# A change to a kernel

A Trainium2 kernel in Tile. Each change is traced through the code before it is run; then its result is given, and at the end why.

## The inputs

From the reference program:

~~~python
D_MODEL = 1024
BATCH = 1
SEQ = 1024
DEPTH = 2
N_MIXERS = 2
CONV_WIDTH = 31
POOL_WINDOWS = (2, 4, 8, 16)
N_POOL_GROUPS = len(POOL_WINDOWS)
POOL_GROUP_DIM = D_MODEL // N_POOL_GROUPS
D_FF = ((8 * D_MODEL // 3 + 255) // 256) * 256
N_ADA = 6
EPS = 1e-6
N_CONV_LAYERS = (DEPTH + 1) // 2
N_POOL_LAYERS = DEPTH // 2
kernel_name = "hybrid_conformer_conv_multiscale_pool_trunk"
_drawn_inputs = setup_inputs
def setup_inputs(seed: int = 0) -> dict:
    key = jax.random.key(seed)
    ks = iter(jax.random.split(key, 32))
    D, F = D_MODEL, D_FF
    nrm = lambda shape, s: jax.random.normal(next(ks), shape, jnp.float32) * s
    return {
        "x": nrm((BATCH, SEQ, D), 1.0),
        "c": nrm((BATCH, D), 1.0),
        "ada_w": nrm((DEPTH, D, N_ADA * D), 0.5 * D ** -0.5),
        "ada_b": nrm((DEPTH, N_ADA * D), 0.01),
        "norm_mix_g": 1.0 + nrm((DEPTH, D), 0.02),
        "norm_ffn_g": 1.0 + nrm((DEPTH, D), 0.02),
        "conv_w1": nrm((N_CONV_LAYERS, D, 2 * D), D ** -0.5),
        "conv_b1": nrm((N_CONV_LAYERS, 2 * D), 0.01),
        "conv_wdw": nrm((N_CONV_LAYERS, CONV_WIDTH, D), CONV_WIDTH ** -0.5),
        "conv_bdw": nrm((N_CONV_LAYERS, D), 0.01),
        "conv_ln_g": 1.0 + nrm((N_CONV_LAYERS, D), 0.02),
        "conv_ln_b": nrm((N_CONV_LAYERS, D), 0.01),
        "conv_w2": nrm((N_CONV_LAYERS, D, D), D ** -0.5),
        "conv_b2": nrm((N_CONV_LAYERS, D), 0.01),
        "pool_w": nrm((N_POOL_LAYERS, N_POOL_GROUPS, POOL_GROUP_DIM, POOL_GROUP_DIM), POOL_GROUP_DIM ** -0.5),
        "pool_ls": 1.0 + nrm((N_POOL_LAYERS, D), 0.02),
        "ffn_w_gate": nrm((DEPTH, D, F), D ** -0.5),
        "ffn_w_up": nrm((DEPTH, D, F), D ** -0.5),
        "ffn_w_down": nrm((DEPTH, F, D), F ** -0.5),
        "final_g": 1.0 + nrm((D,), 0.02),
    }
def setup_inputs(seed=0):
    import zlib
    import numpy as np
    out = dict(_drawn_inputs(seed))
    spreads = {}
    factors = {'ada_b': 2.817,
     'norm_mix_g': 3.078,
     'norm_ffn_g': 2.879,
     'conv_b1': 8.0,
     'conv_bdw': 5.308,
     'conv_ln_g': 3.871,
     'conv_ln_b': 8.0,
     'conv_b2': 5.964,
     'pool_ls': 4.758,
     'final_g': 2.836}
    for name, (base, spread) in spreads.items():
        noise = np.random.default_rng([zlib.crc32(name.encode()), seed]).standard_normal(out[name].shape)
        drawn = base * np.exp(spread * noise) if base else spread * noise
        out[name] = __import__('jax').numpy.asarray(drawn.astype(out[name].dtype))
    for name, factor in factors.items():
        out[name] = (out[name] * factor).astype(out[name].dtype)
    return out
~~~

## The kernel

This version passes the check below. Parts that the changes do not touch are left out, as marked.

~~~python
import math
from contextlib import ExitStack, contextmanager
import concourse.bass as bass
import concourse.tile as tile
from concourse import mybir
from concourse.masks import make_identity
from concourse._compat import with_exitstack
F32 = mybir.dt.float32
F32R = mybir.dt.float32r
I32 = mybir.dt.int32
AF = mybir.ActivationFunctionType
ALU = mybir.AluOpType
MUL, ADD, SUB = ALU.mult, ALU.add, ALU.subtract
P = 128
D = 1024
S = 1024
KT = D // P
F = 2816
NF = F // P
DEPTH = 2
CW = 31
HALO = CW - 1
WINDOWS = (2, 4, 8, 16)
PHALO = max(WINDOWS) - 1
EPS = 1e-6
CHUNKS = ((0, 512), (512, 512))
CENTRED = (0, 2, 3, 1, 5, 6, 4, 7)
ENDS = ((0, 256), (256, 256))
GROUP = 2
W_BUFS = 9
RAW_BUFS = 4
ADA_BUFS = 2
BANKS = 6
HOLD = 1
FIRST = 4
SHARED = (5, 6)
HOLD_LN = 0
PHASED = (7,)
PH = 4
SHIFTS = 8
PHTAPS = 29
PHLEN = 135
OUT_B = 3
LOAD = {"load": 6.0, "late": 15.0, "settle": 8.0, "slow": 18.0, "next": 4.0}
AHEAD = 4
STRETCH = 1.35
LATER = 300
WARM = (22, 10, 6)
EARLY_X = 4
PREPARED = 120
PLAIN = 4
UNTIL = (16, 16, 20)
OUT_AT = 6
DELAY = {"stats": 2.75, "spread": 1.5}
DELAY_BEHIND = {"stats": 8, "spread": 4}
_COLS = {}
_n = 0
for _name, _w in (
    ("ada_b", DEPTH * 6 * KT), ("norm_mix_g", DEPTH * KT), ("norm_ffn_g", DEPTH * KT),
    ("conv_b1", 2 * KT), ("conv_bdw", KT), ("conv_ln_g", KT), ("conv_ln_b", KT), ("conv_b2", KT),
    ("c", KT), ("pool_ls", KT), ("final_g", KT), ("conv_wdw", CW * KT),
):
    _COLS[_name] = _n
    _n += _w
NVEC = _n
class Chunk:
    def __init__(self, i):
        self.i = i
        self.t0, self.n = CHUNKS[i]
        self.width = HALO + self.n
PRICES = {
# ... lines 72 to 76 left out
    def __init__(self, eng, key, clock, prices, order):
        self.eng, self.key, self.clock, self.prices, self.order = eng, key, clock, prices, order
        self.spent = 0.0
    def price(self, name, n, scalars=0):
        fixed, each, scalar = self.prices.get(name, self.prices[""])
        return fixed + n * each + scalars * scalar
    def __getattr__(self, name):
        def issue(out, *args, **kw):
            n = math.prod(out.shape[1:])
            scalars = sum(1 for a in (*args, *kw.values()) if n > 1 and hasattr(a, "shape") and a.shape[-1] == 1)
            cost = self.price(name, n, scalars)
            self.clock[self.key] = max(self.clock[self.key], self.clock["PE"]) + cost
            self.spent += cost
            self.last = self.order(getattr(self.eng, name)(out, *args, **kw))
            return self.last
        return issue
@with_exitstack
def trunk(ctx, tc, xT, c, vec, ada, adan, w1, w2, wgu, wdn, wpl, wph, out):
# ... lines 95 to 97 left out
    V_ = Engine(nc.vector, "V", clock, PRICES["V"], lambda i: order(i))
    G_ = Engine(nc.gpsimd, "G", clock, PRICES["G"], lambda i: order(i))
    S_ = Engine(nc.scalar, "S", clock, PRICES["S"], lambda i: order(i))
# ... lines 101 to 104 left out
    def matmul(out, lhsT, rhs, start, stop, **kw):
        n = out.shape[-1]
        clock["PE"] += n / 2400 * (1 if rhs.dtype == F32R else 4) + 0.0025
        last_mm[0] = nc.tensor.matmul(out, lhsT, rhs, start=start, stop=stop, **kw).ins.name
    def order(ins):
        if behind[0] and last_mm[0] is not None:
            tc.add_manual_dep(ins.ins, last_mm[0], edge, reason="behind the products")
        return ins
    class Dma:
        def dma_start(self, *a):
            return order(nc.sync.dma_start(*a))
    sync = Dma()
    last_load = [None]
    def load_next(dst, src):
        d = nc.sync.dma_start(dst, src)
        if last_load[0] is not None:
            tc.add_manual_dep(d.ins, last_load[0], edge, reason="loads in order")
        last_load[0] = d.ins.name
    def either(n):
        now = clock["PE"]
        v, g = (max(clock[e], now) + engines[e].price("tensor_tensor", n) for e in "VG")
        return V_ if v <= g else G_
    cst = ctx.enter_context(tc.tile_pool(name="cst", bufs=1))
    slots = ctx.enter_context(tc.tile_pool(name="slots", bufs=2 * KT))
    wts = ctx.enter_context(tc.tile_pool(name="wts", bufs=W_BUFS))
    raws = ctx.enter_context(tc.tile_pool(name="raws", bufs=RAW_BUFS))
    tmp = ctx.enter_context(tc.tile_pool(name="tmp", bufs=2))
    ps = ctx.enter_context(tc.tile_pool(name="ps", bufs=BANKS, space=bass.MemoryType.PSUM))
    uid = [0]
    def nm(s):
        uid[0] += 1
        return f"{s}_{uid[0]}"
# ... lines 137 to 140 left out
    def step(t, e):
        behind[0] = not t.urgent
        before = {k: engines[k].spent for k in "VG"}
        with tc.high_priority(offset=0 if t.urgent else -LATER):
            moved = t.step(e)
        behind[0] = False
        for k in "VG":
            clock[k] += (stretch[0] - 1) * (engines[k].spent - before[k])
        return moved
    def pace(ahead=AHEAD):
        for t in [t for t in tasks if t.urgent or getattr(t, "free", False)]:
            while step(t, "V"):
                pass
        moved = True
        while moved and tasks:
            moved = False
            for e in "VG":
                if clock[e] < clock["PE"] + ahead:
                    moved = any(step(t, e) for t in list(tasks)) or moved
    def finish(*these):
        forced[0] = True
        for t in these:
            while not t.done:
                e = "V" if clock["V"] <= clock["G"] else "G"
                o = "VG"[e == "V"]
                if not any(step(q, e) for q in [t] + tasks) and not any(step(q, o) for q in [t] + tasks):
                    raise RuntimeError("nothing moves")
                clock["PE"] = max(clock["PE"], min(clock["V"], clock["G"]))
        forced[0] = False
    class Task:
        def __init__(self, gen, urgent=False, at=None):
            self.gen, self.done, self.urgent, self.until, self.mark = gen, False, urgent, 0.0, None
            tasks.insert(0 if urgent else len(tasks) if at is None else at, self)
        def step(self, e):
            if e != "V" or self.done or clock["PE"] < self.until and not forced[0]:
                return False
            try:
                if self.mark is None:
                    self.mark = clock["PE"] - V_.spent
                said = next(self.gen)
                if said == "wait":
                    return False
# ... lines 183 to 192 left out
    TMPW = max(n for _, n in CHUNKS)
    def slot(ch, name, dt=F32R):
        return slots.tile([P, ch.n], dt, tag=f"s{ch.i}", name=nm(name))
    def wslot(ch, name, dt=F32):
        return slots.tile([P, ch.width], dt, tag=f"u{ch.i}", name=nm(name), bufs=KT)
    def bank(name):
        return ps.tile([P, 512], F32, tag="mm", name=nm(name))
    def spare_bank(name):
        return ps.tile([P, 512], F32, tag="ca", name=nm(name), bufs=2)
    alt = [0]
    def output(name, spread):
        if spread:
            alt[0] += 1
            if alt[0] % 4 == 0:
                return spare_bank(name)
        return bank(name)
    def temp(n, name="t", bufs=0):
        t = tmp.tile([P, TMPW], F32, tag=name if bufs else "t", name=nm(name), bufs=bufs or 4)
        return t[:, :n]
    def window(n, name):
        t = tmp.tile([P, PHALO + TMPW], F32, tag="win", name=nm(name), bufs=3)
        return t[:, :n]
    cact = cst.tile([P, D], F32, name="cact")
    vecs = cst.tile([P, NVEC], F32, name="vecs")
    x = [[cst.tile([P, ch.n], F32, name=f"x_{ch.i}_{k}") for k in range(KT)] for ch in chunks]
    for k in range(KT):
        load_next(x[0][k], xT[:, k, 0 : A.n])
    crow = raws.tile([P, D], F32, tag="raw", name="crow")[0:1]
    nc.scalar.dma_start(crow, c)
    ones = cst.tile([P, P], F32, name="ones")
    V_.memset(ones, 1.0 / D)
    S_.activation(tmp.tile([P, 16], F32, tag="col0", name="first_act", bufs=1)[:, 0:1], ones[:, 0:1], AF.Silu)
    ident = cst.tile([P, P], F32, name="ident")
    make_identity(nc, ident)
    recip = cst.tile([P, PHALO], F32, name="recip")
    for t in range(PHALO):
        G_.memset(recip[:, t : t + 1], 1.0 / (t + 1))
    ccols = cst.tile([P, KT, 32], F32, name="ccols")
    quarters = cst.tile([P, 4], F32, name="quarters")
# ... lines 232 to 235 left out
    def V(name, j, n=1):
        b = _COLS[name] + j
        return vecs[:, b : b + n]
    mod = cst.tile([P, DEPTH * 6 * KT], F32, name="mod")
    gains = cst.tile([P, 4, DEPTH * KT], F32, name="gains")
    scale_m, scale_f, gate_m, gate_f = (gains[:, i] for i in range(4))
    uhalo = cst.tile([P, KT, HALO], F32, name="uhalo")
    phalo = uhalo[:, :, :PHALO]
    st = {}
    def ada_dot(w, l, j, k):
        b = (l * 6 + j) * KT + k
        V_.scalar_tensor_tensor(w, w, 1.0, cact, op0=MUL, op1=MUL, accum_out=mod[:, b : b + 1])
    def ada_load(src):
        w = raws.tile([P, D], F32, tag="ada", name=nm("adaw"), bufs=ADA_BUFS)
        sync.dma_start(w, src)
        return w
    def ada_task(l, js):
        def gen():
            todo = [(j, k) for j in js for k in range(KT)]
            ws = [ada_load(ada[(l * 6 + j) * KT + k]) for j, k in todo[:ADA_BUFS]]
            for i, (j, k) in enumerate(todo):
                yield "next" if lax[0] else "slow"
                ada_dot(ws.pop(0), l, j, k)
                if i + ADA_BUFS < len(todo):
                    j2, k2 = todo[i + ADA_BUFS]
                    ws.append(ada_load(ada[(l * 6 + j2) * KT + k2]))
                if k == KT - 1:
                    ada_post(l, j, 0, KT, G_)
                    ada_done.add((l, j))
        return Task(gen(), False, 0)
    ada_done = set()
    def ada_post(l, j, k, n, eng):
        b = (l * 6 + j) * KT + k
        m = mod[:, b : b + n]
        eng.tensor_tensor(m, m, V("ada_b", b, n), op=ADD)
        ada_gains(l, j, k, n, eng)
# ... lines 272 to 285 left out
    Q = D // 4
    def ada_columns(js):
        todo = [(j, k) for j in js for k in range(KT)]
        src = lambda j, k: adan[k, :, (j - 2) * D : (j - 1) * D]
        ws = [ada_load(src(*t)) for t in todo[:ADA_BUFS]]
        rows, done = None, iter(())
        for i, (j, k) in enumerate(todo):
            if i % ADA_BUFS == 0:
                yield "load" if i else "late"
                next(done, None)
                if k == 0:
                    acc = bank("ada")
                if rows is not None:
                    done, rows = columns_done(j - 1, rows, acc[:, Q : Q + KT]), None
                    next(done)
            w = ws.pop(0)
            for g in range(4):
                matmul(acc[32 * g : 32 * g + 32, :Q], ccols[:, k, :], w[:, g * Q : g * Q + Q], start=k == 0, stop=k == KT - 1)
            clock["PE"] -= 1.3
            if i % ADA_BUFS == ADA_BUFS - 1:
                ws += [ada_load(src(*t)) for t in todo[i + 1 : i + 1 + ADA_BUFS]]
            if k == KT - 1:
                rows = tmp.tile([P, Q], F32, tag="rows", name=nm("rows"), bufs=1)
                S_.copy(rows, acc[:, :Q])
        held_back.append((j, rows))
    held_back = []
    def columns_done(j, rows, cols):
        for h in range(2):
            matmul(cols[:, 4 * h : 4 * h + 4], rows[:, h * P : h * P + P], quarters, start=True, stop=True)
        yield
        m = mod[:, j * KT : (j + 1) * KT]
        V_.tensor_tensor(m.rearrange("p (q h) -> p q h", h=2), cols[:, :KT].rearrange("p (h q) -> p q h", h=2),
                         V("ada_b", j * KT, KT).rearrange("p (q h) -> p q h", h=2), op=ADD)
        ada_gains(0, j, 0, KT, G_)
        ada_done.add((0, j))
    def shift(l, j, k):
        b = (l * 6 + j) * KT + k
        return mod[:, b : b + 1]
    def load_weight(src, n=D, load=nc.sync.dma_start, summed=False, low=None):
        raw = raws.tile([P, D], F32, tag="raw", name=nm("raw"))[:, :n]
        as_src = lambda t: t if len(src.shape) == 2 else t.rearrange("p (a b) -> p a b", a=src.shape[1])
        load(as_src(raw), src)
        hi, lo = (wts.tile([P, D], F32R, tag="w", name=nm("w"))[:, :n] for _ in range(2))
# ... lines 329 to 334 left out
        (low or either(n)).tensor_tensor(lo, raw, hi.bitcast(F32), op=SUB)
        return hi, lo
    def products(out, wt, k, act, first, last, o=0, n=None):
        wk = slice(k * P, (k + 1) * P)
        for i, (wp, a) in enumerate(((0, 0), (0, 1), (1, 0))):
            cols = act[a][:, o : o + n] if n else act[a]
            matmul(out, wt[wp][:, wk], cols, start=first and i == 0, stop=last and i == 2)
    def rsqrt(v, y, t):
        V_.tensor_scalar(y.bitcast(I32), v.bitcast(I32), 1, None, op0=ALU.logical_shift_right)
        V_.tensor_scalar(y.bitcast(I32), y.bitcast(I32), -1, 0x5F3759DF, op0=MUL, op1=ADD)
        yield
        for _ in range(3):
            V_.tensor_tensor(t, v, y, op=MUL)
            yield
            V_.scalar_tensor_tensor(t, t, -0.5, y, op0=MUL, op1=MUL)
            yield
            V_.scalar_tensor_tensor(y, t, 1.5, y, op0=ADD, op1=MUL)
            yield
    def mean_rsqrt(acc, n, keep=False, tag="col1"):
        count = n // P
        yield "stats"
        b = bank("var")
        for i in range(count):
            matmul(b[:, i : i + 1], acc[:, i * P : (i + 1) * P], ones[:, 0:1], start=True, stop=True)
        v, t = b[:, :count], b[:, 16 : 16 + count]
        V_.tensor_scalar(v, v, EPS, None, op0=ADD)
        col = tmp.tile([P, 16], F32, tag=tag, name=nm("col"), bufs=1)[:, :count]
        yield from rsqrt(v, col, t)
        yield "spread"
        r = spare_bank("rstd") if "taps_done" in st else bank("rstd")
        for i in range(count):
            matmul(r[:, i * P : (i + 1) * P], col[:, i : i + 1].broadcast_to([P, P]), ident, start=True, stop=True)
# ... lines 367 to 369 left out
        held = temp(n, "ny", 2)
        S_.copy(held, r)
        return held
    class Squares:
        def __init__(self, ch, psum=False):
            self.ch, self.acc, self.psum = ch, None, psum
        def add(self, k):
            ch = self.ch
            if self.acc is None:
                self.acc = bank("acc") if self.psum else temp(ch.n, "acc", 2)
                S_.activation(self.acc, x[ch.i][k], AF.Square)
            else:
                sq = temp(ch.n)
                S_.activation(sq, x[ch.i][k], AF.Square)
                was = self.acc
                if self.psum and k == KT - 1:
                    self.acc = temp(ch.n, "acc", 2)
                V_.tensor_tensor(self.acc, was, sq, op=ADD)
    def sum_sq(srcs, n):
        acc = None
        for s in srcs:
            if acc is None:
                acc = temp(n, "acc", 2)
                S_.activation(acc, s, AF.Square)
            else:
                sq = temp(n)
                S_.activation(sq, s, AF.Square)
                V_.tensor_tensor(acc, acc, sq, op=ADD)
            yield
        return acc
    def xsub(ch, k, o, n):
        return x[ch.i][k][:, o : o + n]
    def rms(ch, keep=False):
        acc = yield from sum_sq(x[ch.i], ch.n)
        return (yield from mean_rsqrt(acc, ch.n, keep))
    def now(gen):
        while True:
            try:
                next(gen)
            except StopIteration as e:
                return e.value
    def modulated(ch, l, ffn, h, rstd, k):
        lk = l * KT + k
        t = temp(ch.n)
        sc = (scale_f if ffn else scale_m)[:, lk : lk + 1]
        sh = shift(l, 3 if ffn else 0, k)
        V_.scalar_tensor_tensor(t, x[ch.i][k], sc, rstd, op0=MUL, op1=MUL)
        hi, lo = h[k]
        S_.activation(hi, t, AF.Identity, bias=sh)
        V_.scalar_tensor_tensor(lo, t, sh, hi.bitcast(F32), op0=ADD, op1=SUB)
    def norm(ch, l, ffn, key, keep=False, squares=None):
        h = [(slot(ch, "hhi"), slot(ch, "hlo")) for _ in range(KT)]
        st[key] = h
        if squares is not None:
            rstd = yield from mean_rsqrt(squares.acc, ch.n, keep)
        else:
            rstd = yield from rms(ch, keep)
        for k in range(KT):
            modulated(ch, l, ffn, h, rstd, k)
            yield
    units = []
    reserve = [0]
    def unit(emit, *weights):
        units.append((weights, emit))
    class Own:
        def __init__(self, src):
            self.src = src
    def own(unit_):
        return unit_[0], tuple(Own(w) for w in unit_[1])
    def run_units(cap, early):
# ... lines 440 to 444 left out
        def ahead():
            held = sum(cost(w) for w in loaded) + used[0] + reserve[0]
            while queue and (held + cost(queue[0]) <= cap or not loaded or isinstance(queue[0], Pair) and all(
                    isinstance(w, Pair) and w.made is not None for w in loaded)):
                w = queue.pop(0)
                held += cost(w)
                if isinstance(w, Own):
                    loaded.append(load_weight(w.src, low=V_))
                else:
                    loaded.append(w.load() if isinstance(w, Pair) else load_weight(w, summed=True))
                if len(loaded) > 1:
                    break
        st["ahead"] = ahead
        for ws, emit in units:
            took = [0]
            def take():
                ahead()
                w = loaded.pop(0)
                took[0] += cost(w)
                used[0] += cost(w)
                return w
# ... lines 466 to 469 left out
    def conv_u(ch, p):
        u = st["u", ch.i, p] = wslot(ch, "u")
        if ch.i == 0:
            G_.memset(u[:, :HALO], 0.0)
        else:
            G_.tensor_copy(u[:, :HALO], uhalo[:, p, :])
        return u
    def conv_glu(ch, p, ba, bg):
        u = st["u", ch.i, p]
        sg = temp(ch.n)
        S_.activation(sg, bg, AF.Sigmoid, bias=V("conv_b1", KT + p))
        V_.scalar_tensor_tensor(u[:, HALO:], ba, V("conv_b1", p), sg, op0=ADD, op1=MUL)
        if ch.i == 0:
            G_.tensor_copy(uhalo[:, p, :], u[:, ch.n : ch.n + HALO])
    def conv_in(*todo):
        def emit(take):
            got = {}
            for each in todo:
                if each is None:
                    finish(T["norm_b"])
                    continue
                if callable(each):
                    each()
                    continue
                ch, p = each
                conv_u(ch, p)
                wts = got.setdefault(p, [])
                b = [bank("a"), bank("g")]
                for i in range(2):
                    if len(wts) == i:
                        wts.append(take())
                    for k in range(KT):
                        products(b[i], wts[i], k, st["h", ch.i][k], k == 0, k == KT - 1)
                        if k % 4 == 3:
                            pace()
                conv_glu(ch, p, *b)
                if ch.i == 0 and p not in PHASED:
                    T["taps", 0, p] = Taps(A, p)
        tiles = list(dict.fromkeys(e[1] for e in todo if isinstance(e, tuple)))
        unit(emit, *[w1[p, i] for p in tiles for i in range(2)])
    class Taps:
        def __init__(self, ch, p):
            self.ch, self.p, self.done, self.urgent = ch, p, False, False
            self.next, self.acc, self.part, self.busy = 0, None, None, 0
            tasks.append(self)
        def step(self, e):
# ... lines 516 to 519 left out
            if self.done:
                return False
            if self.next < CW - 1:
                if e == "V" and self.acc is None and sum(isinstance(t, Taps) and t.acc is not None for t in tasks) >= 2:
                    return False
                if e == "G":
                    if self.acc is None and self.part is None and sum(isinstance(t, Taps) and t.part is not None for t in tasks) >= 2:
                        return False
                    if self.next >= CW - 3:
                        return False
                j = self.next
                self.next += 1
                if e == "V":
                    src = u[:, j : j + n]
# ... lines 534 to 561 left out
    class Phased:
        def __init__(self, i):
            self.i, self.p = i, PHASED[i]
        def load(self):
            self.w = []
            for g in range(PH):
                for h in range(2):
                    t = slot(A, "wph", F32)
                    nc.sync.dma_start(t, wph[self.i, g][:, h * 512 : h * 512 + 512])
                    self.w += [t[:, m * P : m * P + P] for m in range(SHIFTS // 2)]
        def forward(self):
            u = st["u", 0, self.p][:, : PH * PHLEN].rearrange("p (s q) -> p q s", q=PH)
            self.u = []
            for h in range(2):
                b = bank("ph")
                for i in range(2):
                    g = 2 * h + i
# ... lines 579 to 584 left out
        def conv(self):
            b = bank("pc")
            for g in range(PH):
                for a in range(SHIFTS):
                    matmul(b[:, g * P : g * P + P], self.w[g * SHIFTS + a], self.u[g][:, a : a + P], start=a == 0, stop=a == SHIFTS - 1)
                pace()
            self.y = slot(A, "yph", F32)
            S_.copy(self.y, b)
        def back(self):
            b = bank("pz")
            cols = b.rearrange("p (s q) -> p q s", q=PH)
            for q in range(PH):
# ... lines 597 to 608 left out
    def centred(vs, mean, n):
        held = temp(n, "ny", 2)
        S_.copy(held, mean)
        for k in range(KT):
            if k % 3 == 1:
                G_.tensor_tensor(vs[k], vs[k], held, op=SUB)
            else:
                V_.tensor_tensor(vs[k], vs[k], mean, op=SUB)
        yield
    def silu_in_order(vs, rstd, hv, n):
        last = [None]
        def chained():
            if last[0] is not None:
                tc.add_manual_dep(V_.last.ins, last[0], edge, reason="as the products take them")
            last[0] = V_.last.ins.name
        def scaled(k):
            V_.tensor_tensor(vs[k], vs[k], rstd, op=MUL)
            chained()
            sw = temp(n)
            S_.activation(sw, vs[k], AF.Silu, bias=V("conv_ln_b", k), scale=V("conv_ln_g", k))
            return sw
        ahead = [scaled(0), scaled(1)]
        for k in range(KT):
            sw = ahead.pop(0)
            hi, lo = hv[k]
            if k % 2 == 0:
# ... lines 635 to 646 left out
    def layer_norm_silu(ch):
        n = ch.n
        vs = [st["u", ch.i, k][:, HALO:] for k in range(KT)]
        acc = temp(n, "acc", 2)
        for k in range(1, KT):
            while not (st["taps", ch.i][k - 1] and st["taps", ch.i][k]):
                yield "wait"
            V_.tensor_tensor(acc, vs[0] if k == 1 else acc, vs[k], op=ADD)
            yield
        yield "stats"
        b = bank("mean")
        matmul(b, ones, acc, start=True, stop=True)
        if ch.i == 0:
            yield from centred(vs, b, n)
        else:
            for k in range(KT):
                V_.tensor_tensor(vs[k], vs[k], b, op=SUB)
                yield
        acc = yield from sum_sq([vs[k] for k in CENTRED], n)
        rstd = yield from mean_rsqrt(acc, n)
        S_.activation(tmp.tile([P, 16], F32, tag="col0", name=nm("col"), bufs=1)[:, 0:1], acc[:, 0:1], AF.Silu)
        hv = [(slot(ch, "vhi"), slot(ch, "vlo")) for _ in range(KT)]
        if ch.i == 0:
            yield from silu_in_order(vs, rstd, hv, n)
            st["v", ch.i] = hv
            return
        for k in range(KT):
            V_.tensor_tensor(vs[k], vs[k], rstd, op=MUL)
            sw = temp(n)
            S_.activation(sw, vs[k], AF.Silu, bias=V("conv_ln_b", k), scale=V("conv_ln_g", k))
            hi, lo = hv[k]
            S_.copy(hi, sw)
            either(n).tensor_tensor(lo, sw, hi.bitcast(F32), op=SUB)
            yield
        st["v", ch.i] = hv
    def conv_out(ch, squares, then=None):
        def done(d, b):
            t = temp(ch.n)
            S_.activation(t, b, AF.Identity, bias=V("conv_b2", d))
            xs = x[ch.i][d]
            V_.scalar_tensor_tensor(xs, t, gate_m[:, d : d + 1], xs, op0=MUL, op1=ADD)
            squares.add(d)
        def emit_of(ds):
            def emit(take):
                wts = [take() for _ in ds]
                bs = [bank("y") for _ in ds]
                for k in range(KT):
                    for wt, b in zip(wts, bs):
                        products(b, wt, k, st["v", ch.i][k], k == 0, k == KT - 1)
                    if len(ds) > 1:
                        pace()
                for d, b in zip(ds, bs):
                    done(d, b)
            return emit
        for ds in [(0, 1, 2), *((d,) for d in range(3, KT))]:
            unit(emit_of(ds), *[w2[d] for d in ds])
            if then is not None and len(ds) > 1:
                unit(then)
    def pool_h(ch, l):
        hp = st["hp", ch.i] = [wslot(ch, "hp") for _ in range(KT)]
        for k in range(KT):
            if ch.i == 0:
                G_.memset(hp[k][:, :PHALO], 0.0)
            else:
                G_.tensor_copy(hp[k][:, :PHALO], phalo[:, k, :])
        n = ch.n
        rstd = yield from st.pop(("spread", ch.i))
        for k in range(KT):
            lk = l * KT + k
            t = temp(n)
            V_.scalar_tensor_tensor(t, x[ch.i][k], scale_m[:, lk : lk + 1], rstd, op0=MUL, op1=MUL)
            S_.activation(hp[k][:, PHALO : PHALO + n], t, AF.Identity, bias=shift(l, 0, k))
            yield
        if ch.i == 0:
            for k in range(KT):
                G_.tensor_copy(phalo[:, k, :], hp[k][:, ch.n : ch.n + PHALO])
    def pool_mixed(ch, k):
        w = WINDOWS[k // (KT // len(WINDOWS))]
        h = st["hp", ch.i][k]
        n = ch.n
        end = PHALO + n
        bufs = [window(end, "win") for _ in range(2 if w > 2 else 1)]
        cur, have, i = h, 1, 0
        while have < w:
# ... lines 731 to 746 left out
    def pool_out(ch, l, pair):
        def emit(take):
            wt = take()
            for gi in range(2):
                g = pair * 2 + gi
                for m in range(2):
                    d = g * 2 + m
                    b = output("y", True)
                    for kk in range(2):
                        products(b, wt, (gi * 2 + kk) * 2 + m, st["mx", ch.i, g * 2 + kk], kk == 0, kk == 1)
                    update(ch, d, b, gate_m, l)
                pace()
        unit(emit, wpl[pair])
    def update(ch, d, b, gate, l):
        xs = x[ch.i][d]
        V_.scalar_tensor_tensor(xs, b, gate[:, l * KT + d : l * KT + d + 1], xs, op0=MUL, op1=ADD)
# ... lines 763 to 786 left out
    def ffn_p2(ch, l, fs, pick):
        def emit(take):
            wd = [take() for _ in fs]
            gs = [st.pop(("g", ch.i, f)) for f in fs]
            step_ = 1 if pick or fs[-1] != NF - 1 else 4
            for d0 in range(0, KT, step_):
                ds = range(d0, d0 + step_)
                bs = [output("dn", pick) for _ in ds]
                for i, (g, wt) in enumerate(zip(gs, wd)):
                    for d, b in zip(ds, bs):
                        products(b, wt, d, g, i == 0, i == len(gs) - 1)
                for d, b in zip(ds, bs):
                    update(ch, d, b, gate_f, l)
                pace()
        return emit, tuple(wdn[l, f] for f in fs)
    def ffn(ch, l, pick, at_end=False, start=0, pend=None):
        us = []
        ends = [NF - n for n in range(0, NF - start, GROUP)][::-1]
        for f0, f1 in zip([start] + ends, ends):
            fs = list(range(f0, f1))
            for i, f in enumerate(fs):
                us.append(ffn_p1(ch, l, f, pick, l == 0 and f == 0))
                if i == (len(fs) - 1 if fs[-1] == NF - 1 else 0) and pend is not None:
                    us.append(pend)
            last = at_end and fs[-1] == NF - 1
            pend = ending(ch, l, fs) if last else ffn_p2(ch, l, fs, pick)
        us.append(pend)
        return us
    H = 256
    QUAD = D // 2
    LEFT, RIGHT = slice(0, H), slice(H, 2 * H)
    FRONT, BACK = slice(0, QUAD), slice(QUAD, D)
# ... lines 819 to 844 left out
    class Pair:
        def __init__(self, ch, l, f, which):
            self.ch, self.l, self.f, self.which, self.made = ch, l, f, which, None
        def load(self):
            self.raws, self.srcs = [], []
            for i in range(2):
                raw = raws.tile([P, D], F32, tag="raw", name=nm("raw"))
                src = wgu[self.l, self.f + i, self.which]
                nc.sync.dma_start(raw, src)
                self.raws.append(raw)
                self.srcs.append(src)
            return self
        def prepare(self):
# ... lines 858 to 861 left out
            def halves(src, hi, lo):
                S_.copy(hi, src)
                V_.tensor_tensor(lo, src, f32(hi), op=SUB)
                return hi, lo
            def fresh():
                t = wts.tile([P, D], F32R, tag="w", name=nm("w"))
                return t[:, FRONT], t[:, BACK]
            def summed(src):
                return halves(src, *(wslot(other, n, F32R)[:, :QUAD] for n in ("shi", "slo")))
# ... lines 871 to 888 left out
    def low_by_dma(raw, hi, lo, src):
        S_.copy(hi, raw)
        S_.activation(lo, raw, AF.Copy, scale=-1.0)
        order(nc.gpsimd.dma_start(lo, src, accum_op=ADD))
        clock["G"] = max(clock["G"], clock["PE"]) + 1.0
    def quad(out, w, acts, first):
        for k, act in enumerate(acts):
            cols = slice(k * P, (k + 1) * P)
            for i, (wp, a) in enumerate(((0, 0), (0, 1), (1, 0))):
                matmul(out, w[wp][:, cols], act[a], start=first and k + i == 0, stop=k == len(acts) - 1 and i == 2, skip_group_check=True)
    class Downs:
        def __init__(self, ch, l, fs, dps):
            self.ch, self.l, self.fs, self.dps = ch, l, fs, dps
            self.todo = [d for dp in dps for d in (2 * dp, 2 * dp + 1)]
            self.tiles, self.raw = {}, None
        def fetch(self):
            if self.raw is None:
                self.raw = raws.tile([P, D], F32, tag="raw", name=nm("raw")).rearrange("p (f d) -> p f d", f=2)
                src = wdn[self.l, self.fs[0] : self.fs[0] + 2].rearrange("f p d -> p f d")[:, :, self.dps[0] * 2 * P : (self.dps[1] + 1) * 2 * P]
                nc.sync.dma_start(self.raw, src)
        def load(self, dp):
            if dp in self.tiles or dp not in self.dps:
                return
            self.fetch()
            i = self.dps.index(dp)
            raw = self.raw[:, :, i * 2 * P : (i + 1) * 2 * P]
            wt = wts.tile([P, D], F32R, tag="w", name=nm("w")).rearrange("p (s f d) -> p s f d", s=2, f=2)
            with tc.high_priority(offset=-PREPARED):
                S_.copy(wt[:, 0], raw)
                V_.tensor_tensor(wt[:, 1], raw, f32(wt[:, 0]), op=SUB)
            self.tiles[dp] = wt
        def slot(self):
            d = self.todo.pop(0)
            self.load(d // 2)
            wt = self.tiles[d // 2]
# ... lines 924 to 932 left out
    def ffn_pair(ch, l, me, following, downs, later):
        def emit(take):
# ... lines 935 to 945 left out
            def down():
                if downs is not None and downs.todo:
                    downs.slot()
            if downs is not None:
                downs.load(downs.dps[0])
            if later is not None:
                later.fetch()
            a, e = bank(name), bank(name)
            left, right = e[:, LEFT], e[:, RIGHT]
            r, q = temp(ch.n), temp(ch.n)
# ... lines 956 to 997 left out
    def alone(downs):
        def emit(take):
            while downs.todo:
                downs.slot()
            reserve[0] = 0
        return emit, ()
    def ffn_mixed(ch, l, until, at_end=False):
        before = []
        for f in range(0, PLAIN, 2):
            before += [ffn_p1(ch, l, f, True, False), ffn_p1(ch, l, f + 1, True, False)]
            if f:
                before.insert(-1, own(ffn_p2(ch, l, [f - 2, f - 1], True)))
        mates = [Pair(ch, l, f, which) for f in range(PLAIN, until, 2) for which in range(2)]
        mine, theirs = [None] * len(mates), []
        for i, f in enumerate(range(PLAIN - 2, until - 2, 2)):
            first, second = Downs(ch, l, (f, f + 1), (0, 1)), Downs(ch, l, (f, f + 1), (2, 3))
            for at, d in ((2 * i + 1, first), (2 * i + 2, second)):
                if at < len(mates):
                    mine[at] = d
                else:
                    theirs.append(d)
        last, = theirs
        before.insert(-1, (lambda take: mine[1].fetch(), ()))
        paired = [(lambda take: mates[0].prepare(), ())]
        for i, me in enumerate(mates):
            if i + 1 == len(mates):
                paired.append((lambda take: reserve.__setitem__(0, 2), ()))
            paired.append(ffn_pair(ch, l, me, mates[i + 1] if i + 1 < len(mates) else None, mine[i], (mine + [last])[i + 1]))
        paired.append((lambda take: last.load(last.dps[1]), ()))
        rest = ffn(ch, l, True, at_end, until, ffn_p2(ch, l, [until - 2, until - 1], True))
        rest[1:1] = [alone(last)]
        if not at_end:
            rest[4] = own(rest[4])
        return before, paired, rest
    def ending(ch, l, fs):
        def scaled(k, o, n, rstd, eng):
            xs = xsub(ch, k, o, n)
            eng.tensor_tensor(xs, xs, rstd, op=MUL)
            (nc.scalar if k % 2 else nc.sync).dma_start(out[:, k, ch.t0 + o : ch.t0 + o + n], xs)
        def normed(o, n, acc, last):
            steps = mean_rsqrt(acc, n, not last)
            for said in steps:
                if said in ("stats", "spread"):
                    yield
                if said == "spread":
                    break
            for k in range(KT):
                S_.activation(xsub(ch, k, o, n), xsub(ch, k, o, n), AF.Copy, scale=V("final_g", k))
            r = now(steps)
            if last:
                held = temp(n, "ny", 2)
                S_.copy(held, r)
            for k in range(KT):
                if k % 3 == 2 or not last:
                    scaled(k, o, n, held if last else r, G_)
                else:
                    scaled(k, o, n, r, V_)
                if not last and k % 2:
                    yield
        def emit(take):
            wd = [take() for _ in fs]
            gs = [st.pop(("g", ch.i, f)) for f in fs]
            behind_it = iter(())
            for s, (o, n) in enumerate(ENDS):
                acc = temp(n, "acc", 2)
                banks = {}
                for d in range(KT):
                    if d % 2 == 0:
                        banks = {q: bank("dn") for q in (d, d + 1)}
                        for i, (g, wt) in enumerate(zip(gs, wd)):
                            for q, b in banks.items():
                                products(b[:, :n], wt, q, g, i == 0, i == len(gs) - 1, o, n)
                    b = banks[d]
                    xs = xsub(ch, d, o, n)
                    V_.scalar_tensor_tensor(xs, b[:, :n], gate_f[:, l * KT + d : l * KT + d + 1], xs, op0=MUL, op1=ADD)
                    sq = temp(n) if d else acc
                    S_.activation(sq, xs, AF.Square)
                    if d:
                        V_.tensor_tensor(acc, acc, sq, op=ADD)
                    if d == 3 or d >= 6:
                        next(behind_it, None)
                    pace()
                for _ in behind_it:
                    pass
                behind_it = normed(o, n, acc, s == len(ENDS) - 1)
                next(behind_it)
            for _ in behind_it:
                pass
        return emit, tuple(wdn[l, f] for f in fs)
    def final(ch):
        acc = yield from sum_sq(x[ch.i], ch.n)
        rstd = yield from mean_rsqrt(acc, ch.n, True)
        for k in range(KT):
            xs = x[ch.i][k]
            V_.scalar_tensor_tensor(xs, xs, V("final_g", k), rstd, op0=MUL, op1=MUL)
            nc.sync.dma_start(out[:, k, ch.t0 : ch.t0 + ch.n], xs)
            yield
    spread_c = [bank("c") for _ in range(2)]
    for h in range(2):
        matmul(spread_c[h], ones[0:1, :], crow[:, h * 512 : h * 512 + 512], start=True, stop=True)
    idle = spare_bank("idle")
    def warm(count):
        for _ in range(count):
            matmul(idle[:, :P], ones, ones, start=True, stop=True)
# ... lines 1102 to 1112 left out
    for h in range(2):
        S_.activation(cact[:, h * 512 : h * 512 + 512], spread_c[h], AF.Silu, scale=float(D))
        tc.add_manual_dep(S_.last.ins, squared, edge, reason="behind the squares")
    load_next(vecs, vec)
    S_.activation(ccols[:, :, 0], V("c", 0, KT), AF.Silu)
    scale_b = cst.tile([P, KT], F32, name="scale_b")
    G_.tensor_scalar(scale_b, V("ada_b", KT, KT), 1.0, None, op0=ADD)
    G_.tensor_tensor(scale_b, scale_b, V("norm_mix_g", 0, KT), op=MUL)
    ada_m = ada.rearrange("(l j k) p d -> l k p j d", l=DEPTH, j=6)
    w1k = w1[0:FIRST].rearrange("a b p (k m) -> k p (a b) m", k=KT)
    def ada_pair(k):
        w = [wts.tile([P, D], F32, tag="w", name=nm("adaw")) for _ in range(2)]
        for j in (1, 0):
            load_next(w[j], ada_m[0, k][:, j, :])
        return w
    def behind_that(name, reason):
        tc.add_manual_dep(V_.last.ins, name, edge, reason=reason)
        return V_.last.ins.name
    def gain_of(k):
        S_.activation(scale_m[:, k : k + 1], mod[:, KT + k : KT + k + 1], AF.Identity, bias=scale_b[:, k : k + 1], scale=V("norm_mix_g", k))
    warm(WARM[0])
    b = bank("var")
    count = A.n // P
    for i in range(count):
# ... lines 1137 to 1139 left out
    at = behind_that(summed, "while the tensor engine sums")
# ... lines 1141 to 1143 left out
    at = behind_that(at, "in order")
    col = tmp.tile([P, 16], F32, tag="col1", name=nm("col"), bufs=1)[:, :count]
    now(rsqrt(v, col, t))
    rooted = V_.last.ins.name
    warm(WARM[1])
    r = bank("rstd")
    for i in range(count):
        matmul(r[:, i * P : (i + 1) * P], col[:, i : i + 1].broadcast_to([P, P]), ident, start=True, stop=True)
    warm(WARM[2])
    rstd_a = temp(A.n, "ny", 2)
    h_a = st["h", 0] = [(slot(A, "hhi"), slot(A, "hlo")) for _ in range(KT)]
    fb = [bank("first") for _ in range(BANKS)] + [spare_bank("first") for _ in range(2 * FIRST - BANKS)]
    for k in range(KT + 1):
        if 0 < k < KT:
# ... lines 1158 to 1169 left out
        if k < KT:
# ... lines 1171 to 1185 left out
            else:
                first_hi = S_.last.ins.name
                raw = raws.tile([P, D], F32, tag="raw", name=nm("raw"))
                load_next(raw.rearrange("p (a b) -> p a b", a=2 * FIRST), w1k[0])
                wt = [wts.tile([P, D], F32R, tag="w", name=nm("w")) for _ in range(2)]
                S_.copy(wt[0], raw)
                S_.copy(rstd_a, r)
                tc.add_manual_dep(S_.last.ins, first_hi, edge, reason="the first tile reads the bank")
# ... lines 1194 to 1202 left out
        for k in range(EARLY_X + i, KT, 2):
            load_next(x[1][k], xT[:, k, B.t0 : B.t0 + B.n])
    for p in range(FIRST):
        conv_u(A, p)
        conv_glu(A, p, fb[2 * p], fb[2 * p + 1])
    st["taps", 0], st["taps", 1] = [False] * KT, [False] * KT
    T = {}
    def put(name, gen, urgent=False):
        def emit(take):
            T[name] = Task(gen(), urgent)
        unit(emit)
    def need(*names):
        unit(lambda take: finish(*(T[n] for n in names)))
    def taps(ch, *ps):
        def emit(take):
            for p in ps:
                T["taps", ch.i, p] = Taps(ch, p)
        unit(emit)
    def ada_need(*names):
        def emit(take):
            while not all(n in ada_done for n in names):
                forced[0] = True
                t = T["ada", names[0][0]]
                e = "V"
                if not step(t, e):
                    raise RuntimeError("nothing moves")
            forced[0] = False
        unit(emit)
    def ada_first(take):
        T["ada", 0] = Task(ada_columns((2, 3, 4, 5)), False, 0)
        T["ada", 0].free = True
    unit(ada_first)
    def norm_first():
        squares = Squares(B, True)
        for k in range(KT):
            squares.add(k)
            yield
        yield "settle"
        yield from norm(B, 0, False, ("h", 1), squares=squares)
    unit(lambda take: T.__setitem__("norm_b", Task(norm_first(), True)))
    taps(A, *range(FIRST))
    for p in range(FIRST, SHARED[0]):
        conv_in((A, p))
    ph = Phased(0)
    conv_in(*[(A, p) for p in SHARED], None, *[(B, p) for p in SHARED])
    conv_in((A, KT - 1), ph.load, (B, KT - 1), ph.forward)
    put("ln_a", lambda: layer_norm_silu(A), True)
    rest = list(range(SHARED[0]))
    for p in rest[: len(rest) - HOLD - HOLD_LN]:
        conv_in((B, p))
        if p < 2:
            unit(lambda take, piece=(ph.conv, ph.back)[p]: piece())
    unit(lambda take: finish(T["ada", 0]))
    unit(lambda take: finish(*(T["taps", 0, p] for p in range(KT) if p not in PHASED)))
    for p in rest[len(rest) - HOLD - HOLD_LN : len(rest) - HOLD]:
        conv_in((B, p))
    need("ln_a")
    sq_a = Squares(A)
    conv_out(A, sq_a, lambda take: [now(columns_done(*g, bank("adac"))) for g in held_back])
    unit(lambda take: T.__setitem__("norm_a", Task(norm(A, 0, True, ("h", 0), squares=sq_a), True)))
    for p in rest[len(rest) - HOLD :]:
        conv_in((B, p))
    need("norm_a")
    unit(lambda take: stretch.__setitem__(0, STRETCH))
    unit(lambda take: T.__setitem__(("ada", 1), ada_task(1, range(6))))
    taps(B, *range(KT))
    put("ln_b", lambda: layer_norm_silu(B))
    fa = ffn(A, 0, False)
    for i, (e, ws) in enumerate(fa):
        if i == len(fa) - OUT_B:
            need("ln_b")
            sq_b = Squares(B)
            conv_out(B, sq_b)
            unit(lambda take: T.__setitem__("norm_bf", Task(norm(B, 0, True, ("h", 1), squares=sq_b), True)))
        unit(e, *ws)
    need("norm_bf")
    unit(lambda take: stretch.__setitem__(0, 1.0))
    def pool_stats(ch):
        acc = yield from sum_sq(x[ch.i], ch.n)
        steps = st["spread", ch.i] = mean_rsqrt(acc, ch.n, True, "col2")
        for said in steps:
            if said == "spread":
                break
            yield said
    def pool(ch):
        st["mx"] = True
        yield from pool_h(ch, 1)
        for k in range(KT):
            yield from pool_mixed(ch, k)
    unit(lambda take: (lax.__setitem__(0, True), st.__setitem__("taps_done", True)))
    def add(us):
        for e, ws in us:
            unit(e, *ws)
    def pooled(us, ch, out_at):
        if ch.i == 0:
            ada_need((1, 0), (1, 1), (1, 2))
        put(("pool", ch.i), lambda: pool(ch))
        for i, (e, ws) in enumerate(us):
            if i == out_at:
                need(("pool", ch.i))
                for q in range(2):
                    pool_out(ch, 1, q)
                if ch.i == 0:
                    ada_need((1, 3), (1, 4), (1, 5))
                put(("nf", ch.i), lambda: norm(ch, 1, True, ("hn", ch.i), True))
            unit(e, *ws)
        need(("nf", ch.i))
        unit(lambda take: st.__setitem__(("h", ch.i), st["hn", ch.i]))
    def paired(ch, us):
        need(("T", ch.i))
        add(us)
    before, pairs, rest = ffn_mixed(B, 0, UNTIL[0])
    put(("T", 1), lambda: combined(B))
    add(before[:2])
# ... lines 1317 to 1319 left out
    paired(B, pairs)
    pooled(rest[:-1], A, OUT_AT)
    before, pairs, rest_a = ffn_mixed(A, 1, UNTIL[1])
    add(before[:1] + rest[-1:])
    put(("T", 0), lambda: combined(A))
    add(before[1:2])
# ... lines 1326 to 1329 left out
    pooled(rest_a[:-1], B, OUT_AT)
    before, pairs, rest = ffn_mixed(B, 1, UNTIL[2], True)
    add(before[:1] + rest_a[-1:])
    put(("T", 1), lambda: combined(B))
    add(before[1:])
    put("final_a", lambda: final(A))
    paired(B, pairs)
    add(rest)
    run_units(W_BUFS, early)
def kernel(x, c, ada_w, ada_b, norm_mix_g, norm_ffn_g, conv_w1, conv_b1, conv_wdw, conv_bdw, conv_ln_g,
# ... lines 1340 to 1343 left out
    A = lambda a: np.ascontiguousarray(np.asarray(a))
# ... lines 1345 to 1347 left out
    def tiles(w, f):
        w = np.asarray(w)
        return w.reshape(w.shape[0] // P, P, f, P).transpose(2, 1, 0, 3).reshape(f, P, -1)
# ... lines 1351 to 1361 left out
    arrays = {
        "xT": A(np.asarray(x)[0].T.reshape(KT, P, S).transpose(1, 0, 2)),
        "c": A(c),
        "vec": A(vec.T),
        "ada": A(np.asarray(ada_w).transpose(0, 2, 1).reshape(DEPTH * 6 * KT, P, D)),
        "adan": A(np.asarray(ada_w)[0, :, 2 * D :].reshape(KT, P, 4 * D)),
        "w1": A(np.stack([t1[:KT], t1[KT:]], axis=1)),
# ... lines 1369 to 1376 left out
    for name, a in arrays.items():
        feed[f"in_{name}_dram"] = a
        args.append(nc.dram_tensor(f"in_{name}_dram", a.shape, mybir.dt.from_np(a.dtype), kind="ExternalInput").ap())
    args.append(nc.dram_tensor("out_0_dram", (P, KT, S), F32, kind="ExternalOutput").ap())
# ... lines 1381 to 1386 left out
~~~

## The check

Each version is built for the chip and then run in the instruction-level simulator with its race detector on. The run must end, and the outputs must be finite and agree with the reference within bounds. A version can fail by a data race, a semaphore race, a deadlock, NaN or inf, wrong values, a read of memory that it has not written, or a refusal by the build. The simulator fills memory that was never written with NaN and refuses most reads of bytes that still belong to an earlier tile. Tile gives a tile its slot at its first write; tiles of one tag take their slots in the order in which the code first writes them, while other ready work may be reordered; a deadlock over slots is found when the kernel is built.

## Change 1, to the kernel above

~~~diff
--- before.py
+++ after.py
@@ -31,10 +31,10 @@
 RAW_BUFS = 4
 ADA_BUFS = 2
 BANKS = 6
-HOLD = 1
+HOLD = 0
 FIRST = 4
 SHARED = (5, 6)
-HOLD_LN = 0
+HOLD_LN = 1
 PHASED = (7,)
 PH = 4
 SHIFTS = 8
@@ -698,7 +698,8 @@
                 for d, b in zip(ds, bs):
                     done(d, b)
             return emit
-        for ds in [(0, 1, 2), *((d,) for d in range(3, KT))]:
+        n = 2 if ch.i else 3
+        for ds in [range(n), *((d,) for d in range(n, KT))]:
             unit(emit_of(ds), *[w2[d] for d in ds])
             if then is not None and len(ds) > 1:
                 unit(then)
@@ -1027,7 +1028,8 @@
         rest = ffn(ch, l, True, at_end, until, ffn_p2(ch, l, [until - 2, until - 1], True))
         rest[1:1] = [alone(last)]
         if not at_end:
-            rest[4] = own(rest[4])
+            for i in (4, 5, -1):
+                rest[i] = own(rest[i])
         return before, paired, rest
     def ending(ch, l, fs):
         def scaled(k, o, n, rstd, eng):
@@ -1229,7 +1231,7 @@
             forced[0] = False
         unit(emit)
     def ada_first(take):
-        T["ada", 0] = Task(ada_columns((2, 3, 4, 5)), False, 0)
+        T["ada", 0] = Task(ada_columns((2, 3, 4)), False, 0)
         T["ada", 0].free = True
     unit(ada_first)
     def norm_first():
@@ -1258,13 +1260,20 @@
         conv_in((B, p))
     need("ln_a")
     sq_a = Squares(A)
-    conv_out(A, sq_a, lambda take: [now(columns_done(*g, bank("adac"))) for g in held_back])
+    gates = ada_columns((5,))
+    def spread_held(take):
+        now(columns_done(*held_back.pop(), bank("adac")))
+    def gates_ahead(take):
+        spread_held(take)
+        next(gates)
+    conv_out(A, sq_a, gates_ahead)
+    unit(lambda take: next(gates))
     unit(lambda take: T.__setitem__("norm_a", Task(norm(A, 0, True, ("h", 0), squares=sq_a), True)))
     for p in rest[len(rest) - HOLD :]:
         conv_in((B, p))
     need("norm_a")
+    unit(lambda take: next(gates))
     unit(lambda take: stretch.__setitem__(0, STRETCH))
-    unit(lambda take: T.__setitem__(("ada", 1), ada_task(1, range(6))))
     taps(B, *range(KT))
     put("ln_b", lambda: layer_norm_silu(B))
     fa = ffn(A, 0, False)
@@ -1274,7 +1283,12 @@
             sq_b = Squares(B)
             conv_out(B, sq_b)
             unit(lambda take: T.__setitem__("norm_bf", Task(norm(B, 0, True, ("h", 1), squares=sq_b), True)))
+        if i == GROUP + 1:
+            unit(spread_held)
+            unit(lambda take: T.__setitem__(("ada", 1), ada_task(1, range(6))))
         unit(e, *ws)
+        if i < GROUP:
+            unit(lambda take: next(gates, None))
     need("norm_bf")
     unit(lambda take: stretch.__setitem__(0, 1.0))
     def pool_stats(ch):
~~~

### Trace

1. Hunks in order.
 - Constants: `HOLD = 0`, `HOLD_LN = 1`. This changes the slices of `rest` and so the place of `conv_in((B, 4))`, which uses tag u1 and two "mm" banks.
 - `conv_out`: the first group becomes `range(n)` with n = 2 for chunk B and 3 for A. It touches w2 tiles (tag "w") and the "y" banks.
 - `ffn_mixed`: `rest[4]`, `rest[5]` and `rest[-1]` are wrapped by `own`, which changes how their weights are loaded.
 - `ada_first`: columns (2, 3, 4) instead of (2, 3, 4, 5).
 - After `need("ln_a")`: a generator `gates = ada_columns((5,))`, the functions `spread_held` and `gates_ahead`, and two `next(gates)` units. The layer-1 `ada_task` is removed here. It touches tags "ada" (2 buffers) and "rows" (1 buffer), and "mm" banks.
 - ffn(A) loop: `spread_held` and the layer-1 `ada_task` go in at `i == GROUP + 1`; `next(gates, None)` follows units 0 and 1.

2. Slices. `rest = list(range(SHARED[0]))` is [0, 1, 2, 3, 4].
 - `rest[: len(rest) - HOLD - HOLD_LN]` is rest[:4] in both versions. The `HOLD_LN` slice becomes rest[4:5] = [4] (it was empty). `rest[len(rest) - HOLD :]` is rest[5:] = [], not the whole list, since the index is 5 and not -0.
 - Each p of B is therefore still emitted once: 5, 6, 7, 0 to 3, then 4. `st["h", 1]` comes from `norm_b`, finished by the `None` entry in the shared unit. The u1 tag has KT = 8 buffers for eight u tiles, so moving the eighth forward needs no release. `taps(B, ...)` comes after it.

3. Can the moved `conv_in` starve `ln_a` of banks or temporaries?
 - It opens "a" and "g", two of six "mm" banks. `ln_a` takes "mean", "var" and "rstd" in turn, so at most 2 + 3 are in use even if all three are alive. `T["ada", 0]` has been finished, so its accumulator is no longer held.
 - The temporary `sg` is one of four "t" buffers, while `silu_in_order` starts with two in `ahead`. Part of that loop is left out. `conv_in((B, 0))` to `((B, 3))` are already emitted after `put("ln_a", ...)`, so `sg` was already meeting the same task. Release of the `sw` tiles depends on the hi and lo writes, not on `sg`. No cycle appears in the printed lines.

4. `conv_out` for B: the groups are range(2), (2,), (3,), ..., (7,), covering d = 0 to 7 once. For A they are range(3), (3,), ..., (7,).
 - `emit_of(ds)` binds `ds`; `done` uses `ch.n`, so the new local `n` shadows nothing. `len(ds) > 1` and iteration work on a range. Two weights for B are four "w" tiles against nine; three were six. `then` is queued once, for A only, because only range(3) is longer than one.

5. `own` indices. With until = 16, `ffn(..., start=16)` has ends [18, 20, 22] and yields p1(16), p2(14,15), p1(17), p1(18), p2(16,17), p1(19), p1(20), p1(21), p2(18,19), p2(20,21).
 - After `rest[1:1] = [alone(last)]` the list has eleven entries: index 4 is p1(18), 5 is p2(16,17), and -1 is p2(20,21).
 - `own` maps `unit_[1]`; p2 returns `tuple(wdn[l, f] for f in fs)`, and `before` already holds an owned p2. None of the three is `alone`, and none is wrapped twice.
 - `ahead` tests `isinstance(w, Own)` first and calls `load_weight(w.src, low=V_)`. The low part then is `raw - hi` on the Vector engine, from SBUF tiles, the same split. Lines 329 to 334 and `cost` are left out; an Own already passes through both at index 4.
 - Could raw tiles be held longer into a deadlock? The raw waits for its hi and lo writes, which wait for two "w" slots held under the cap. That is a wait on earlier products only.

6. First columns task. todo has 24 entries, j = 2, 3, 4. At j = 3, k = 0, `columns_done(j - 1, ...)` starts for 2; at j = 4, k = 0, for 3. The following even step finishes each through `next(done, None)`. The end appends (4, rows).
 - gate_m (j = 2) is read by `done` in `conv_out(A)`: written during the task, which `finish(T["ada", 0])` completes earlier.
 - Shift j = 3 is also complete. Scale j = 4 is now the one held back. Its reader is `modulated` in `norm_a`. `gates_ahead` runs `spread_held` after the first `conv_out` unit, and the `norm_a` Task is created only after all of `conv_out(A)`. The write precedes the read in the code, so Tile orders it.

7. The `gates` generator by hand. todo = (5,0) to (5,7); yields stand at i = 0, 2, 4, 6.
 - Call 1 (`gates_ahead`): loads k = 0, 1 and yields "late".
 - Call 2 (unit after `conv_out`): `acc = bank("ada")`, products k = 0, 1, loads 2, 3.
 - Call 3 (after `need("norm_a")`): k = 2, 3, loads 4, 5.
 - Call 4 (after ffn unit 0): k = 4, 5, loads 6, 7.
 - Call 5 (after unit 1): k = 6, 7, `S_.copy(rows, acc[:, :Q])`, appends (5, rows) and ends; `next(gates, None)` absorbs the StopIteration.
 The bare `next` calls are 1 to 3, none of which can end the generator. The source columns are `3 * D : 4 * D` of `adan`, whose width is 4D, so in bounds.

8. Is `held_back` ever empty at a pop? Pop 1 takes (4, rows), leaving []. Call 5 appends (5, rows). Pop 2 is at i = 3, after call 5. Each pop finds one entry. The single "rows" buffer is rewritten in call 5, after the matmuls of pop 1 have read the old tile.

9. Is gate_f of layer 0 written before use? `fa` is p1(0), p1(1), p1(2), p2(0,1), p1(3), ... Index 3 is the first p2, hence the first `update(..., gate_f, l)`. `spread_held` is a unit just in front of it and calls `ada_gains(0, 5, ...)`; that body is left out, but it is the same call `columns_done` made for j = 5 before. The order is right by exactly one unit.

10. Bank held open. `acc` stays live from call 2 to call 5 while norm_a's "var" and "rstd" and the p1 banks come and go. If slots rotated strictly, a seventh tile would wait on `acc`. Tile allocates from a free pool, and `ada_columns` as a task already held `acc` over many `conv_in` banks; the other five recycle without needing it.
 - The accumulation: four groups on partitions 32g to 32g+31 of one bank. The Trainium skill (PSUM page) says the bits are cleared per bank × quadrant, so the four starts do not clear one another, and other matmuls go to other banks.

11. Tag "ada" and the moved `ada_task(1)`. Its two first loads come at unit 3, after the last gates products; call 5 loads nothing, as `todo[8:10]` is empty. Two buffers suffice and writes follow their readers. `ada_need((1, 0), ...)` looks up `T["ada", 1]` in `pooled`, much later, and forces steps until done. The layer-1 columns of `scale_m` and the rest of layer 1 are not read before that.

12. Weighing. Every moved producer still precedes its reader, and every generator count matches its calls. The riskiest new access is `gate_f` in the p2 at fa index 3; the `unit(spread_held)` at `i == GROUP + 1` closes it. The remaining risk is a slot deadlock from `acc` or from Own loads through hidden lines, with no printed support. Forecast: the version should pass.

Verdict before the run: it passes the check (chance of passing: 88 in 100).

### Result

The version passed the check.

## Why change 1 passed

A near version deadlocked:

~~~text
DeadlockException: Deadlock detected!
Tile adaw_530_2836 (needed by I-2837, InstDMACopy from kernel.py::115) is waiting for a slot of tag 'ada' of pool 'raws' (bufs=2); all of that tag's slots are held by adaw_516_2774, adaw_517_2776.
Tile raw_602_3243 (needed by I-3244, InstDMACopy from kernel.py::327) is waiting for a slot of tag 'raw' of pool 'raws' (bufs=4); all of that tag's slots are held by raw_564_3042, raw_568_3054, raw_584_3144, raw_589_3153.
[cut]
~~~

From that version to this one:

~~~diff
--- before.py
+++ after.py
@@ -1275,5 +1275,4 @@
     unit(lambda take: next(gates))
     unit(lambda take: stretch.__setitem__(0, STRETCH))
-    unit(lambda take: T.__setitem__(("ada", 1), ada_task(1, range(6))))
     taps(B, *range(KT))
     put("ln_b", lambda: layer_norm_silu(B))
@@ -1287,4 +1286,5 @@
         if i == GROUP + 1:
             unit(spread_held)
+            unit(lambda take: T.__setitem__(("ada", 1), ada_task(1, range(6))))
         unit(e, *ws)
         if i < GROUP:
~~~

The place most likely to break is the two-slot tag "ada". Both users fill it: `gates`, hand-stepped between units, and `ada_task`, whose first act is two `ada_load` calls. The code keeps them apart. At `i == GROUP + 1` the unit creating `ada_task(1, range(6))` follows both `next(gates, None)` calls, so all eight gates tiles have been loaded and their products written before the layer-1 task asks for a slot.

The near version created that task straight after the third `next(gates)`, when gates tiles k = 4 and 5 were loaded and unread and k = 6 and 7 not yet loaded. The message shows `adaw_530_2836` waiting while `adaw_516_2774` and `adaw_517_2776` hold both slots. Likely 516 and 517 belong to one user and 530 to the other; the message does not say which. If the task holds both slots, its tiles are read only by dots written later, and `order` puts those behind the latest product, which PE, kept in written order, issues after the gates products whose loads still wait for a slot. The wait for `raw_602_3243` shows the weight stream caught too; the rest is cut. The rule, from the message and the check: first writes of a tag follow code order, and a slot cycle is refused at build.

`gate_f` is also ready: `unit(spread_held)` stands before the first p2.

The trace in hindsight. The forecast was right. Step 11 decided it: the layer-1 loads come after the last gates products, and call 5 loads nothing because `todo[8:10]` is empty. Step 12 instead ranked `gate_f` as the riskiest access, though the near version broke on the "ada" tag.

Step 4 is false in "because only range(3) is longer than one": `range(2)` for B has length 2. B queues no `then` because `conv_out(B, sq_b)` leaves it None; the conclusion stands.

Step 9 is inexact in "a unit just in front of it" and "by exactly one unit": the unit that creates the layer-1 task stands between `unit(spread_held)` and the p2. The order it concludes is right.

Steps 3, 5 and 9 lean partly on left-out lines (`silu_in_order`, `load_weight`, `cost`, `ada_gains`). The pass settles their open doubts in the checker: no slot cycle from `acc` or the Own loads. A chip run is not run.

To carry over. When a generator is stepped by hand between units, check that its last load and read of a small shared tag are written before another task on that tag is created.
